# A change to a kernel

A Trainium2 kernel in raw Bass. Each change is traced through the code before it is run; then its result is given, and at the end why.

## The inputs

From the reference program:

~~~python
D_MODEL = 1024
BATCH = 1
SEQ = 256
DEPTH = 2
N_MIXERS = 4
D_FF = 2816
EPS = 1e-6
S5_GROUP = 16
S5_GROUPS = D_MODEL // S5_GROUP
S5_STATE = 64
DT_MIN = 1e-3
DT_MAX = 1e-1
CONV_W = 31
GM_CHUNK = 128
GM_E = 2 * D_MODEL
GM_HEADS = 8
HEAD_DIM = 64
AT_HEADS = D_MODEL // HEAD_DIM
PATTERNS = ((128, 1), (512, 4), (2048, 16))
N_PATTERNS = len(PATTERNS)
BLOCK = 128
NUM_BUCKETS = 32
MAX_DISTANCE = 2048
N_A_LAYERS = DEPTH // 2
N_B_LAYERS = DEPTH - N_A_LAYERS
ALPHA = (2.0 * DEPTH) ** 0.25
BETA = (8.0 * DEPTH) ** -0.25
LN_EPS = 1e-5
NEG_INF = -1e30
RET_HEADS = 4
RET_QK_DIM = D_MODEL // RET_HEADS
RET_V_DIM = 2 * D_MODEL // RET_HEADS
RET_CHUNK = 128
RET_IN = 2 * RET_HEADS * RET_QK_DIM + 2 * RET_HEADS * RET_V_DIM
NSA_HEADS = 16
NSA_GROUPS = 4
NSA_REP = NSA_HEADS // NSA_GROUPS
NSA_HEAD_DIM = D_MODEL // NSA_HEADS
N_BRANCH = 3
CMP_STRIDE = 16
CMP_LEN = 2 * CMP_STRIDE
CMP_HIDDEN = 256
SLC_BLOCK = 64
SLC_TOPK = 16
WINDOW = 512
Q_BLOCK = 128
PEER_HEADS = 8
def setup_inputs(seed=0):
    out = dict(first_inputs(seed))
    for name, value in second_inputs(seed + 1).items():
        if name != "x":
            out[name + "_2"] = value
    return out
def setup_inputs(seed=0):
    import zlib
    import numpy as np
    out = dict(_drawn_inputs(seed))
    spreads = {}
    factors = {'s5_a_re': 200.0,
     's5_b_glu': 8.0,
     'cv_b_in': 6.198,
     'cv_dw_b': 3.854,
     'cv_ln_b': 6.541,
     'cv_b_out': 4.499,
     'ada_b_2': 3.247,
     'kv_ada_b_2': 29.218,
     'cmp_pe_2': 8.0,
     'cmp_b1_2': 64.0,
     's5_a_im': 15.884,
     's5_log_dt': 15.933,
     's5_b_re': 23.762,
     's5_b_im': 24.406,
     's5_c_re': 23.658,
     's5_c_im': 24.693}
    for name, (base, spread) in spreads.items():
        noise = np.random.default_rng([zlib.crc32(name.encode()), seed]).standard_normal(out[name].shape)
        drawn = base * np.exp(spread * noise) if base else spread * noise
        out[name] = jnp.asarray(drawn.astype(out[name].dtype))
    for name, factor in factors.items():
        out[name] = (out[name] * factor).astype(out[name].dtype)
    return out
~~~

## The kernel

This version passes the check below. Parts that the changes do not touch are left out, as marked.

~~~python
from contextlib import ExitStack, contextmanager
import numpy as np
import concourse.bass as bass
from concourse import mybir
ALU = mybir.AluOpType
ACT = mybir.ActivationFunctionType
AX = mybir.AxisListType
F32 = mybir.dt.float32
F32R = mybir.dt.float32r
U32 = mybir.dt.uint32
I32 = mybir.dt.int32
P = 128
D = 1024
KC = D // P
T = 256
TT = T // P
FF = 2816
TILE = 1024
RING = 4
HALVES = 4
HALF = TILE // 2
# ... lines 22 to 25 left out
GROUPS, STATE, GH = 64, 64, 16
ST = GROUPS * STATE // P
TAPS = 31
RH, RDK, RDV = 4, 256, 512
NG, NR, HD = 4, 4, 64
NH = NG * NR
# ... lines 32 to 38 stand in the diff
_at = 0
for _name, _n in (("norm_pre", 6 * KC), ("s5_d", KC), ("s5_b_glu", KC), ("cv_b_in", 2 * KC), ("cv_dw", TAPS * KC),
                  ("cv_dw_b", KC), ("cv_ln_g", KC), ("cv_ln_b", KC), ("c", KC), ("cmp_b1", 4), ("cmp_pe", 32)):
    COLS[_name] = _at
    _at += _n
NCOLS = _at
# ... lines 45 to 48 left out
class Kernel:
    pass
class Ring:
    def __init__(self, k, total):
        self.k, self.total = k, total
        self.landed = [k.nc.alloc_semaphore(f"landed{j}") for j in range(RING)]
# ... lines 55 to 57 left out
        self.early = k.nc.alloc_semaphore("early")
        self.issued = self.next = self.n_early = 0
    def take(self, n):
        first = self.next
        self.next += n
        return first
# ... lines 64 to 67 left out
    def wait_split(self, pe, n, half, i=0):
        pe.wait_ge(self.lo_done, 2 * n + half + 1 + 2 * RING * i)
    def wait_used(self, eng, n, more=0):
        eng.wait_ge(self.used, 2 * n + 2 + 2 * more)
    def split_hi(self, act, n, i=0):
        act.wait_ge(self.landed[n % RING], 16 * (n // RING + 1) + 16 * i)
        for half in range(2):
            if not known(i) or n >= 2:
                act.wait_ge(self.used, 2 * n + half - HALVES + 1 + 2 * RING * i)
            act.activation(self.part(n, half, 0), self.raw(n, half), ACT.Copy).then_inc(self.hi_done, 1)
    def split_lo(self, v, n, i=0):
        for half in range(2):
            v.wait_ge(self.hi_done, 2 * n + half + 1 + 2 * RING * i)
            v.tensor_tensor(self.part(n, half, 1), self.raw(n, half), self.part(n, half, 0).bitcast(F32),
                            ALU.subtract).then_inc(self.lo_done, 1)
    def stream(self, sp, early=()):
        for dst, src in early:
            sp.dma_start(dst, src).then_inc(self.early, 16)
            self.n_early += 16
        end = min(self.total, self.next + RING)
        n = self.issued
        def load(n, i=0):
            if not known(i) or n >= RING:
                sp.wait_ge(self.lo_done, 2 * (n - RING) + 2 + 2 * RING * i)
            sp.dma_start(self.k.ring[:, n % RING, :], self.k.dram["wts"][n + i * RING]).then_inc(self.landed[n % RING], 16)
# ... lines 93 to 105 left out
        if early:
            sp.wait_ge(self.early, self.n_early)
@contextmanager
def stage(k, names):
    nc = k.nc
    k.stages += 1
    sems = {n: nc.alloc_semaphore(f"{n}_{k.stages}") for n in names.split()}
    with nc.Block(no_gpsimd_drain=True) as block:
        yield sems, block
    nc.clear_and_free_semaphores(list(sems.values()))
    nc.all_engine_barrier()
class Steps:
    def __init__(self, eng, sem):
        self.eng, self.sem, self.n = eng, sem, 0
# ... lines 120 to 127 left out
def known(v):
    return isinstance(v, int)
def rounds(eng, n, unroll, body):
# ... lines 131 to 137 left out
        first = full * unroll
    else:
        first = unroll
# ... lines 141 to 145 left out
def bc(ap, shape):
    return ap.broadcast_to(shape)
def to_columns(k, rms=None, mod=None):
    with stage(k, "squared rooted normed turned dve hi") as (s, block):
        @block.sync
        def _(sp):
            k.w.stream(sp)
        @block.scalar
        def _(act):
# ... lines 155 to 160 left out
            for kp in range(4):
                act.wait_ge(s["turned"], kp + 1)
                for kc in (2 * kp, 2 * kp + 1):
                    at = (kc % 2) * T
                    scale = col(k, "norm_pre", rms * KC + kc) if rms is not None else 1.0
                    act.activation(k.hT[:, 0, kc, :], k.ps[:, 4 + kp, at:at + T], ACT.Copy, scale=scale).then_inc(s["hi"], 1)
        @block.vector
        def _(v):
# ... lines 169 to 177 left out
            else:
                sc, sh = mod
                for tt in range(TT):
                    st.link(v.scalar_tensor_tensor(k.tmp[:, tt, :], sc, 1.0, k.x[:, tt, :], ALU.add, ALU.mult))
                    v.tensor_tensor(k.tmp[:, tt, :], k.tmp[:, tt, :], sh, ALU.add).then_inc(s["normed"], 1)
            for kc in range(KC):
                v.wait_ge(s["hi"], kc // 2 * 2 + 2)
                at = (kc % 2) * T
                scale = col(k, "norm_pre", rms * KC + kc) if rms is not None else 1.0
# ... lines 187 to 189 left out
        def _(pe):
            pe.wait_ge(s["normed"], TT)
            for kp in range(4):
# ... lines 193 to 196 left out
                last.then_inc(s["turned"], 1)
def rows_to_columns(k, src):
    with stage(k, "turned hi") as (s, block):
        @block.sync
        def _(sp):
            k.w.stream(sp)
        @block.tensor
        def _(pe):
            for c2 in range(KC // 2):
                for c in (2 * c2, 2 * c2 + 1):
                    for tt in range(TT):
                        at = (c % 2) * T + tt * P
                        last = pe.transpose(k.ps[:, 4 + c2, at:at + P], src[:, tt, c * P:(c + 1) * P], k.ident[:, :])
                last.then_inc(s["turned"], 1)
        two = lambda ap: ap.rearrange("p (c t) -> p c t", c=2)
        @block.scalar
        def _(act):
            for c2 in range(KC // 2):
                act.wait_ge(s["turned"], c2 + 1)
                act.activation(k.hT[:, 0, 2 * c2:2 * c2 + 2, :], two(k.ps[:, 4 + c2, :]), ACT.Copy).then_inc(s["hi"], 1)
        @block.vector
        def _(v):
            for c2 in range(KC // 2):
                v.wait_ge(s["hi"], c2 + 1)
                v.tensor_tensor(k.hT[:, 1, 2 * c2:2 * c2 + 2, :], two(k.ps[:, 4 + c2, :]),
                                k.hT[:, 0, 2 * c2:2 * c2 + 2, :].bitcast(F32), ALU.subtract)
def split_columns(k, src, n=KC):
    with stage(k, "hi") as (s, block):
        dst = [part(k, p, n, src.shape[2]) for p in range(2)]
        @block.sync
        def _(sp):
            k.w.stream(sp)
        @block.scalar
        def _(act):
            for h in range(2):
                c = slice(h * n // 2, (h + 1) * n // 2)
                act.activation(dst[0][:, c], src[:, c], ACT.Copy).then_inc(s["hi"], 1)
        @block.vector
        def _(v):
            for h in range(2):
                c = slice(h * n // 2, (h + 1) * n // 2)
                v.wait_ge(s["hi"], h + 1)
                v.tensor_tensor(dst[1][:, c], src[:, c], dst[0][:, c].bitcast(F32), ALU.subtract)
# ... lines 240 to 243 left out
        last = pe.matmul(out, a(x), b(y), start=start and x + y == 0, stop=stop and x == 1)
    return last
def residual_rms(k, row, coef, bias_row=None):
    with stage(k, "g_in b_in squared rooted dve biased") as (s, block):
        @block.sync
        def _(sp):
            sp.dma_start(k.row[:, 0, :], k.dram["rows"][ROWS[row]]).then_inc(s["g_in"], 16)
            if bias_row:
                sp.dma_start(k.row[:, 1, :], k.dram["rows"][ROWS[bias_row]]).then_inc(s["b_in"], 16)
            k.w.stream(sp)
# ... lines 254 to 289 left out
def residual_ln(k, gate, ln_g, ln_b, early=()):
    with stage(k, "g_in b_in rooted eps_in dve") as (s, block):
        @block.sync
        def _(sp):
            sp.dma_start(k.row[:, 0, :], k.dram["rows"][ROWS[ln_g]]).then_inc(s["g_in"], 16)
            sp.dma_start(k.row[:, 1, :], k.dram["rows"][ROWS[ln_b]]).then_inc(s["b_in"], 16)
            k.w.stream(sp, early)
        @block.scalar
        def _(act):
            act.wait_ge(s["eps_in"], 1)
            act.activation(k.stat[:, 34:36], k.stat[:, 32:34], ACT.Sqrt).then_inc(s["rooted"], 1)
# ... lines 301 to 331 left out
def splitting(k, block, first, n, after=None, act_first=None):
# ... lines 333 to 344 left out
    def _(v):
        def tile(f, j, i):
            k.w.split_lo(v, first + j, i)
        rounds(v, n, RING, tile)
def column_product(k, pe, n, out, i=0):
    for half in range(2):
# ... lines 351 to 356 left out
def row_product(k, pe, n, out, lhsT, start, stop, i=0):
    for half in range(2):
        k.w.wait_split(pe, n, half, i)
        for tt in range(TT):
            last = products(pe, out(tt, half), lambda lo: lhsT(lo, tt), lambda lo: k.w.part(n, half, lo), start, stop)
        last.then_inc(k.w.used, 1)
def project_columns(k, n, evacuate, early=()):
    first = k.w.take(n)
    with stage(k, "stored") as (s, block):
        @block.sync
        def _(sp):
            k.w.stream(sp, early)
        @block.tensor
        def _(pe):
            def tile(f, j, i):
                if not known(f) or f >= 4:
                    pe.wait_ge(s["stored"], f - 3)
                column_product(k, pe, first + j, k.ps[:, 4 + j % 4, 0:T], i)
            rounds(pe, n, RING, tile)
        def after(act, f):
            k.w.wait_used(act, first + f)
            evacuate(act, f, k.ps[:, 4 + f % 4, 0:T]).then_inc(s["stored"], 1)
        splitting(k, block, first, n, after)
def project_rows(k, groups=1, evacuate=None, start=True, stop=True):
    n = KC * groups
    first = k.w.take(n)
    with stage(k, "stored") as (s, block):
        @block.sync
        def _(sp):
            k.w.stream(sp)
        @block.tensor
        def _(pe):
            for f in range(n):
                g, kc = f // KC, f % KC
                if g >= 2 and kc == 0:
                    pe.wait_ge(s["stored"], 4 * (g - 1))
# ... lines 393 to 395 left out
        def after(act, f):
            if f % KC == KC - 1:
                g = f // KC
                k.w.wait_used(act, first + f)
                for tt in range(TT):
                    for half in range(2):
                        evacuate(act, g, tt, half, k.ps[:, 4 * (g % 2) + 2 * tt + half, :]).then_inc(s["stored"], 1)
        splitting(k, block, first, n, after if evacuate else None)
MOD_SEMS = "m_bias m_out m_stored"
class Modulation:
    def __init__(self, k, first_row, ng, scratch, bank, s):
        self.k, self.row, self.ng, self.s = k, first_row, ng, s
        self.first = k.w.take(KC * ng)
        self.n = KC * ng
        self.bias = scratch[0:ng, 0:D]
        self.kept = scratch[P - 32:P - 31, 0:D]
        self.bank = bank
    def load(self, sp):
        sp.dma_start(self.bias, self.k.dram["mod_bias"][self.row:self.row + self.ng, :]).then_inc(self.s["m_bias"], 16)
# ... lines 415 to 431 left out
    def keep(self, act, g):
# ... lines 433 to 437 left out
        for half in range(2):
            act.activation(self.kept[:, half * HALF:(half + 1) * HALF], k.ps[p, self.bank + half, :],
                           ACT.Copy).then_inc(self.s["m_out"], 1)
        act.wait_ge(self.s["m_out"], 2 * (g + 1))
        act.dma_start(k.mod_rows[self.row + g:self.row + g + 1, :], self.kept).then_inc(self.s["m_stored"], 16)
    def scalar(self, act, begin=0, end=None):
        end = self.n if end is None else end
        for f in range(begin, end):
            if f >= 2 and (f - 2) % KC == KC - 1:
                self.keep(act, (f - 2) // KC)
            self.k.w.split_hi(act, self.first + f)
        if end == self.n:
            self.keep(act, self.ng - 1)
            act.wait_ge(self.s["m_stored"], 16 * self.ng)
    def gpsimd(self, pool):
# ... lines 453 to 461 stand in the diff
    steady = first + 2 * ups
    BODY = 4
    with stage(k, "activated multiplied gated_hi gated") as (s, block):
        @block.sync
        def _(sp):
            k.w.stream(sp, early)
        def turns(i):
            return i * (BODY * per // RING)
        @block.tensor
        def _(pe):
            def up(f, bank, n, i):
                if not known(f) or f >= 4:
                    pe.wait_ge(s["multiplied"], f - 3)
                for u in range(ups):
                    column_product(k, pe, n + u, k.ps[:, 4 + bank, u * T:(u + 1) * T], turns(i))
            def down(f, buf, n, i, start=False, stop=False):
                pe.wait_ge(s["gated"], f + 1)
                row_product(k, pe, n, lambda tt, half: k.ps[:, 2 * tt + half, :],
                            lambda lo, tt: k.gatedT[:, buf, lo, tt * P:(tt + 1) * P], start, stop, turns(i))
# ... lines 481 to 487 stand in the diff
            for f in (items - 2, items - 1):
                down(f, f % 2, first + n_tiles - items + f, 0, stop=f == items - 1)
        def splits(eng, split, post):
            for n in range(2 * ups):
                split(eng, first + n, 0)
# ... lines 493 to 497 left out
            rounds(eng, items - 2, BODY, one)
            post(items - 1, items - 1)
# ... lines 500 to 502 left out
        def _(act):
            def item(f, j):
                if known(f) and f == 0:
                    k.w.wait_used(act, first + ups - 1)
                elif known(f) and f == 1:
                    k.w.wait_used(act, first + 2 * ups - 1)
                else:
                    k.w.wait_used(act, steady + ups - 1 - 2 * per, f * per)
                if not known(f) or f >= 2:
                    act.wait_ge(s["gated"], f - 1)
                act.activation(k.acted[:, j % 2, :], k.ps[:, 4 + j % 4, 0:T], func).then_inc(s["activated"], 1)
            splits(act, k.w.split_hi, item)
        @block.vector
        def _(v):
            def item(f, j):
                v.wait_ge(s["activated"], f + 1)
                v.tensor_tensor(k.acted[:, j % 2, :], k.acted[:, j % 2, :], factor(f, j % 4), ALU.mult).then_inc(s["multiplied"], 1)
            splits(v, k.w.split_lo, item)
        @block.gpsimd
        def _(pool):
            def item(f, j, i):
# ... lines 524 to 526 left out
                pool.tensor_tensor(k.gatedT[:, j % 2, 0, :], k.acted[:, j % 2, :], bc(k.iota[:, 0:1], [P, T]),
                                   ALU.subtract).then_inc(s["gated_hi"], 1)
                pool.wait_ge(s["gated_hi"], f + 1)
                pool.tensor_tensor(k.gatedT[:, j % 2, 1, :], k.acted[:, j % 2, :], k.gatedT[:, j % 2, 0, :].bitcast(F32),
                                   ALU.subtract).then_inc(s["gated"], 1)
            rounds(pool, items, BODY, item)
def ffn(k, i, j, early=()):
# ... lines 534 to 536 left out
def s5(k):
# ... lines 538 to 560 left out
    with stage(k, "loaded dt_exp mag_exp red sines zeroed dve " + MOD_SEMS) as (s, block):
        mod = Modulation(k, 0, 4, k.g2[:, :], 6, s)
        @block.sync
        def _(sp):
            for n, (dst, src) in enumerate(((par[:, A_RE, :], k.dram["s5_par"][0]), (par[:, A_IM, :], k.dram["s5_par"][1]),
                                            (par[:, DT, :], k.dram["s5_par"][2]), (b_re, k.dram["s5_bc"][0]), (b_im, k.dram["s5_bc"][1]),
                                            (c_re, k.dram["s5_bc"][2]), (c_im, k.dram["s5_bc"][3]))):
                sp.dma_start(dst, src).then_inc(s["loaded"], 16)
            mod.load(sp)
            k.w.stream(sp)
        @block.tensor
        def _(pe):
            mod.tensor(pe)
        @block.scalar
        def _(act):
# ... lines 576 to 581 left out
            act.activation(par[:, SINH, :], par[:, RED, :], ACT.Sin, scale=0.5).then_inc(s["sines"], 1)
            mod.scalar(act)
        @block.gpsimd
        def _(pool):
            for m in (*bx, *cx):
                pool.memset(m, 0.0).then_inc(s["zeroed"], 1)
            mod.gpsimd(pool)
        @block.vector
        def _(v):
# ... lines 591 to 643 left out
            for n in range(8):
                m = 1 << n
                cb, sb = (bc(q(a).unsqueeze(2), [P, ST, m]) for a in (pc, psn))
                lo, hi = slice(0, m), slice(m, 2 * m)
# ... lines 648 to 663 left out
    with stage(k, "turned bT_in") as (s, block):
        @block.sync
        def _(sp):
            k.w.stream(sp)
        @block.tensor
        def _(pe):
            for n in range(2):
                for c in range(KC):
                    last = pe.transpose(k.ps[:, 2 * n + c // 4, (c % 4) * P:(c % 4 + 1) * P],
                                        bx[n][:, 4 * c:4 * c + 4, :].rearrange("p s h -> p (s h)"), k.ident[:, :])
                last.then_inc(s["turned"], 1)
        @block.vector
        def _(v):
            for n in range(2):
                v.wait_ge(s["turned"], n + 1)
                v.tensor_copy(bT[n], k.ps[:, 2 * n:2 * n + 2, :].rearrange("p b (c m) -> p (b c) m", m=P))
    with stage(k, "bu_ready bu_read dve zed back pool read y_ready y_read gel") as (s, block):
        @block.sync
        def _(sp):
            k.w.stream(sp)
        @block.tensor
        def _(pe):
            def bu(t):
                c, j = t // 4, t % 4
                rows = slice(32 * j, 32 * j + 32)
# ... lines 689 to 710 left out
        def _(v):
            st = Steps(v, s["dve"])
            for t in range(ST):
                v.wait_ge(s["bu_ready"], t + 1)
                cb, sb = (bc(x[:, t, :].unsqueeze(1), [P, 2, T]) for x in (cosT, sinT))
# ... lines 716 to 733 left out
        def _(pool):
            for t in range(ST):
                v = pool
                v.wait_ge(s["zed"], t + 1)
                cb, sb = (bc(x[:, t, :].unsqueeze(1), [P, 2, T]) for x in (cosT, sinT))
# ... lines 739 to 751 left out
        def _(act):
            for c in range(KC):
                act.wait_ge(s["y_ready"], 4 * c + 4)
                act.activation(yT[:, c, :], uT[:, c, :], ACT.Copy, scale=col(k, "s5_d", c)).then_inc(s["gel"], 1)
                act.wait_ge(s["gel"], c + 1)
                act.activation(cy[:, c, :], k.ps[:, c % 2, 0:T], ACT.Copy).then_inc(s["y_read"], 1)
    with stage(k, "sum") as (s, block):
        @block.vector
        def _(v):
            v.tensor_tensor(yT, yT, cy, ALU.add).then_inc(s["sum"], 1)
        @block.scalar
        def _(act):
            act.wait_ge(s["sum"], 1)
            act.activation(yT, yT, ACT.Gelu_apprx_tanh)
    split_columns(k, yT)
    project_columns(k, KC, lambda act, f, ps: act.activation(uT[:, f, :], ps, ACT.Sigmoid, bias=col(k, "s5_b_glu", f)))
    with stage(k, "gated") as (s, block):
        @block.vector
        def _(v):
            v.tensor_tensor(yT, yT, uT, ALU.mult).then_inc(s["gated"], 1)
# ... lines 772 to 774 left out
def conv(k):
# ... lines 776 to 790 left out
    with stage(k, "dve tap mean_in centred squared_ var_in rooted normed " + MOD_SEMS) as (s, block):
        mod = Modulation(k, 4, 5, k.g2[:, :], 6, s)
        @block.sync
        def _(sp):
            mod.load(sp)
            k.w.stream(sp)
        @block.gpsimd
        def _(pool):
            mod.gpsimd(pool)
        @block.vector
        def _(v):
# ... lines 802 to 816 left out
            v.tensor_tensor(z, z, mean, ALU.subtract).then_inc(s["centred"], 1)
# ... lines 818 to 823 left out
            v.tensor_tensor(z, z, bc(rstd.unsqueeze(1), [P, KC, T]), ALU.mult).then_inc(s["normed"], 1)
# ... lines 825 to 836 left out
        def _(act):
            mod.scalar(act)
            act.wait_ge(s["dve"], 4)
            act.activation(sd, sd, ACT.Sqrt).then_inc(s["rooted"], 1)
            act.wait_ge(s["normed"], 1)
            for f in range(KC):
                act.activation(sq[:, f, :], z[:, f, :], ACT.Silu, scale=col(k, "cv_ln_g", f), bias=col(k, "cv_ln_b", f))
# ... lines 844 to 848 left out
def retention(k):
# ... lines 850 to 858 left out
    half = view(22528, 8, T)
    prob = view(24576, 2, 384)
    to_columns(k, mod=(mod_row(k, 1), mod_row(k, 0)))
    project_columns(k, 16, lambda act, f, ps: act.activation(raw[:, f, :], ps, ACT.Copy))
    def store(act, g, tt, h, ps):
        cols = slice((g % 2) * 1024 + h * 512, (g % 2) * 1024 + h * 512 + 512)
        if g < 2:
            return act.activation(val[:, tt, cols], ps, ACT.Copy)
        return act.activation(gate[:, tt, cols], ps, ACT.Silu)
    project_rows(k, 4, store)
    with stage(k, "loaded dve scored decayed summed st mv eps_in rooted done_ scaled") as (s, block):
        @block.sync
        def _(sp):
            sp.dma_start(dec, k.dram["decay"]).then_inc(s["loaded"], 16)
            sp.dma_start(rope, k.dram["rope"]).then_inc(s["loaded"], 16)
            k.w.stream(sp)
        @block.vector
        def _(v):
# ... lines 877 to 882 left out
            cb, sb = (bc(rope[:, n, :].unsqueeze(1), [P, 8, T]) for n in range(2))
# ... lines 884 to 890 left out
            for h in range(RH):
                v.wait_ge(s["scored"], h + 1)
# ... lines 893 to 918 left out
        def _(act):
            for h in range(RH):
                act.wait_ge(s["eps_in"], h + 1)
                act.activation(k.stat[:, 34:36], k.stat[:, 32:34], ACT.Sqrt).then_inc(s["rooted"], 1)
        @block.tensor
        def _(pe):
            pe.wait_ge(s["scaled"], 1)
            def score(h):
# ... lines 927 to 934 left out
                last.then_inc(s["scored"], 1)
# ... lines 936 to 952 left out
def peer(k, layer, sc, sh):
# ... lines 954 to 963 left out
    ci = big[:, 20224:20480].bitcast(U32).rearrange("p (t h n) -> p t h n", t=TT, h=PH)
    ca = big[:, 20480:20736].bitcast(U32).rearrange("p (t h n) -> p t h n", t=TT, h=PH)
    caf = big[:, 20736:20992].rearrange("p (t h n) -> p t h n", t=TT, h=PH)
    pick = big[:, 20992:21760].rearrange("p (w t m) -> p w t m", w=3, t=TT)
    sm = big[:, 21760:21792]
# ... lines 969 to 988 stand in the diff
            for tt in range(TT):
                for g in range(4):
                    if tt:
                        pe.wait_ge(s["stored"], g + 1)
                    for c in range(4 * g, 4 * g + 4):
# ... lines 994 to 1001 stand in the diff
                    last = pe.transpose(k.ps[:, w, tt * P:(tt + 1) * P], pick[:, w, tt, :], k.ident[:, :])
            last.then_inc(s["turned"], 1)
        @block.scalar
        def _(act):
            for n in range(8):
# ... lines 1007 to 1018 stand in the diff
            def best16(rows):
                for r, vo, io in rows:
                    st.done(v.max(vo[:, 0:8], r))
                st.wait()
                for r, vo, io in rows:
                    st.done(v.max_index(io[:, 0:8], vo[:, 0:8], r))
                st.wait()
                for r, vo, io in rows:
                    st.done(v.match_replace(r, vo[:, 0:8], r, -3.0e38))
                st.wait()
                for r, vo, io in rows:
# ... lines 1030 to 1034 left out
            for tt in range(TT):
                v.wait_ge(s["stored"], 4 * tt + 4)
# ... lines 1037 to 1048 left out
            v.tensor_tensor(cvf, cvf, bc(sm[:, 0:16].unsqueeze(2), [P, TT * PH, PTOP]), ALU.subtract).then_inc(s["maxed"], 1)
            for side, (op, n) in enumerate(((ALU.logical_shift_right, 4), (ALU.bitwise_and, 15))):
                st.link(v.tensor_scalar(ca, ci, n, None, op))
                st.link(v.tensor_copy(caf, ca))
                for tt in range(TT):
                    st.done(v.tensor_tensor(eq[:, tt], bc(caf[:, tt].unsqueeze(3), [P, PH, PTOP, PTOP]),
                                            bc(k.iota[:, 0:PTOP].unsqueeze(1).unsqueeze(1), [P, PH, PTOP, PTOP]), ALU.is_equal))
                st.wait()
                for tt in range(TT):
                    rows = sif[:, tt].rearrange("p (h c) n -> p c h n", c=2)[:, side]
                    st.done(v.tensor_tensor(eq[:, tt], eq[:, tt], bc(rows.unsqueeze(2), [P, PH, PTOP, PTOP]), ALU.mult))
                st.wait()
                for tt in range(TT):
                    st.done(v.tensor_reduce(pick[:, side, tt, :].rearrange("p (h a) -> p h a", h=PH), eq[:, tt], AX.X, ALU.add))
                st.wait()
            v.wait_ge(s["exped"], 1)
            st.link(v.tensor_reduce(sm[:, 16:32], cvf, AX.X, ALU.add))
            st.link(v.reciprocal(sm[:, 16:32], sm[:, 16:32]))
            v.tensor_tensor(pick[:, 2].rearrange("p t (h n) -> p (t h) n", h=PH), cvf,
# ... lines 1068 to 1077 stand in the diff
        def second(eng, g, b, qs):
            for q in qs:
                t = g * 4 + q
                last = eng.tensor_scalar(one2[:, b, q, :], k.iota[:, :], pick_at(1, t), pick_at(2, t), ALU.is_equal, ALU.mult)
            return last
        @block.vector
        def _(v):
            def group(g, j, i):
                b = j % 2
                if not known(g) or g >= 2:
                    v.wait_ge(s["scattered"], g - 1)
                t4 = k.pickT[:, 0, 4 * g:4 * g + 4] if known(g) else k.pickT[:, 0, bass.ds(g * 4, 4)]
# ... lines 1090 to 1096 stand in the diff
                b = j % 2
                if not known(g) or g >= 2:
                    pool.wait_ge(s["scattered"], g - 1)
                second(pool, g, b, ON_GPSIMD).then_inc(s["second_p"], 1)
            for g in range(groups):
                group(g, g % 4, 0)
        @block.tensor
        def _(pe):
            def group(g, j, i):
# ... lines 1106 to 1113 stand in the diff
                last.then_inc(s["scattered"], 1)
            rounds(pe, groups, 4, group)
# ... lines 1116 to 1128 stand in the diff
    blk = big[:, 2048:3968].rearrange("p (c m n) -> p c m n", c=2, m=16)
    hid = big[:, 4096:4336].rearrange("p (c h n) -> p c h n", c=2, h=2)
    hidv = big[:, 4608:5632].rearrange("p (h g r n) -> p h g r n", h=2, g=NG, r=NR)
    w2k = big[:, 5632:5888].rearrange("p (h n) -> p h n", h=2)
    w2v = big[:, 5888:6016].rearrange("p (h n) -> p h n", h=2)
    mod = lambda j: big[:, 26624 + 1024 * j:27648 + 1024 * j]
    to_columns(k, mod=(mod(1), mod(0)))
    def keep(act, f, ps):
        if f < 8:
            act.activation(kvs[0:64, f, :], ps[0:64, 0:T], ACT.Copy)
            return act.activation(kvs[64:128, f, 0:T - 1], ps[64:128, 1:T], ACT.Copy)
        return act.activation(k.kT[:, f - 8, :], ps, ACT.Copy)
    project_columns(k, 16, keep, early)
    first = k.w.take(4)
    with stage(k, "blocked") as (s, block):
        @block.sync
        def _(sp):
            k.w.stream(sp)
# ... lines 1147 to 1163 left out
        def _(v):
            for c in range(2):
                for m in range(16):
                    v.tensor_scalar(blk[:, c, m, :].rearrange("p (g n) -> p g n", g=NG),
                                    kvs[:, 4 * c:4 * c + 4, 2 * m:2 * m + CS * (NCMP - 1) + 1:CS],
                                    col(k, "cmp_pe", 16 * c + m), None, ALU.add).then_inc(s["blocked"], 1)
    split_columns(k, blk.rearrange("p c m n -> p (c m) n"), 32)
    first = k.w.take(8)
    NB = NG * NCMP
    with stage(k, "w2_in gelued spread zeroed multiplied kept") as (s, block):
        @block.sync
        def _(sp):
            sp.dma_start(w2k, k.dram["cmp_w2k"]).then_inc(s["w2_in"], 16)
            sp.dma_start(w2v, k.dram["cmp_w2v"]).then_inc(s["w2_in"], 16)
            k.w.stream(sp)
# ... lines 1179 to 1204 left out
        def _(act):
            for f in range(8):
                k.w.split_hi(act, first + f)
            for c in range(2):
                k.w.wait_used(act, first + 4 * c + 3)
                for h in range(2):
                    act.activation(hid[:, c, h, :], k.ps[:, 2 * c + h, 0:NB], ACT.Gelu_apprx_tanh,
                                   bias=col(k, "cmp_b1", 2 * c + h)).then_inc(s["gelued"], 1)
# ... lines 1213 to 1231 left out
def nsa(k):
# ... lines 1233 to 1246 left out
    to_columns(k, mod=(mod_row(k, 1), mod_row(k, 0)))
    project_columns(k, KC, lambda act, f, ps: act.activation(qT[:, f, :], ps, ACT.Copy, scale=float(HD) ** -0.5))
    first = k.w.take(1)
    with stage(k, "loaded") as (s, block):
        @block.sync
        def _(sp):
            sp.dma_start(mask, k.dram["mask"]).then_inc(s["loaded"], 16)
            sp.dma_start(cmask, k.dram["cmask"]).then_inc(s["loaded"], 16)
            sp.wait_ge(s["loaded"], 32)
            k.w.stream(sp)
# ... lines 1257 to 1271 left out
    for qt in range(TT):
# ... lines 1273 to 1276 left out
        with stage(k, "scored dve maxed exped picked turned kept") as (s, block):
            @block.sync
            def _(sp):
                k.w.stream(sp)
            @block.tensor
            def _(pe):
# ... lines 1283 to 1287 left out
                last.then_inc(s["scored"], 1)
                pe.wait_ge(s["picked"], 1)
# ... lines 1290 to 1292 left out
                last.then_inc(s["turned"], 1)
            @block.vector
            def _(v):
# ... lines 1296 to 1298 left out
                v.wait_ge(s["scored"], 1)
# ... lines 1300 to 1305 left out
                v.tensor_tensor(c, c, bc(cst[:, 0:16].unsqueeze(2), [P, NH, NCMP]), ALU.subtract).then_inc(s["maxed"], 1)
                v.wait_ge(s["exped"], 1)
# ... lines 1308 to 1311 left out
                v.tensor_tensor(c, c, bc(cst[:, 48:64].unsqueeze(2), [P, NH, NCMP]), ALU.mult).then_inc(s["picked"], 1)
                v.wait_ge(s["turned"], 1)
                v.tensor_copy(csT, k.ps[:, 5, :].rearrange("p (g q) -> p g q", g=NG))
            @block.scalar
            def _(act):
                act.wait_ge(s["maxed"], 1)
                act.activation(cs[:, :, 0:NCMP], cs[:, :, 0:NCMP], ACT.Exp).then_inc(s["exped"], 1)
        with stage(k, "scored dve minned exped weighed turned back summed stored") as (s, block):
            @block.sync
            def _(sp):
                k.w.stream(sp)
            two = lambda ap: ap[:, 0:2 * nk].rearrange("p (b n) -> p b n", b=2)
            @block.tensor
            def _(pe):
                def score(h):
# ... lines 1327 to 1332 left out
                    last.then_inc(s["scored"], 1)
                def turn(h):
# ... lines 1335 to 1339 left out
                    last.then_inc(s["turned"], 1)
                def values(h):
                    r, g, j = slice(64 * (h % 2), 64 * (h % 2) + 64), h // NR, h % NR
                    pe.wait_ge(s["back"], h + 1)
                    if h >= 4 and h % 2 == 0:
                        pe.wait_ge(s["stored"], h // 2 - 1)
# ... lines 1346 to 1362 left out
            def _(v):
                st = Steps(v, s["dve"])
                def head_max(h):
                    v.wait_ge(s["scored"], h + 1)
                    if h >= 2:
                        v.wait_ge(s["exped"], 2 * (h - 1))
# ... lines 1369 to 1371 left out
                def head_weigh(h):
                    v.wait_ge(s["exped"], 2 * (h + 1))
                    st.link(v.reciprocal(small[:, h % 2, 6:8], small[:, h % 2, 4:6]))
                    st.link(v.tensor_tensor(small[:, h % 2, 8:10], small[:, h % 2, 6:8], gate[:, 1:3, h], ALU.mult))
                    if h >= 2:
                        v.wait_ge(s["turned"], h - 1)
                    v.tensor_tensor(two(pr[:, h % 2]), two(pr[:, h % 2]),
                                    bc(small[:, h % 2, 8:10].unsqueeze(2), [P, 2, nk]), ALU.mult).then_inc(s["weighed"], 1)
                def head_back(h):
                    v.wait_ge(s["turned"], h + 1)
# ... lines 1382 to 1392 left out
            def _(act):
                for h in range(NH + 3):
                    if h < NH:
                        act.wait_ge(s["minned"], h + 1)
                        if h >= 2:
                            act.wait_ge(s["turned"], h - 1)
                        for b in range(2):
                            act.activation(pr[:, h % 2, b * nk:(b + 1) * nk], sm[:, h % 2, b * nk:(b + 1) * nk], ACT.Exp,
                                           bias=small[:, h % 2, 2 + b:3 + b],
                                           accum_out=small[:, h % 2, 4 + b:5 + b]).then_inc(s["exped"], 1)
                    if h >= 3 and h % 2 == 0:
                        act.wait_ge(s["summed"], h - 2)
                        act.activation(oT[:, h // 2 - 2, qs], k.ps[:, (h // 2) % 2, 0:P], ACT.Copy).then_inc(s["stored"], 1)
# ... lines 1406 to 1408 left out
def build(nc, dram, out, total):
    with ExitStack() as ctx:
        def sb(name, shape, dt=F32):
            return ctx.enter_context(nc.sbuf_tensor(name, shape, dt))
        k = Kernel()
        k.nc, k.stages, k.dram = nc, 0, dram
        k.ring = sb("ring", [P, RING, TILE])
        k.x = sb("x", [P, TT, D])
        k.hT = sb("hT", [P, 2, KC, T], F32R)
        k.parts = sb("parts", [P, HALVES, 2, HALF], F32R)
        k.tmp = sb("tmp", [P, TT, D])
        k.big_t = sb("big", [P, PK * T])
        k.big = k.big_t[:, :]
        k.g2 = sb("g2", [P, D])
        k.cols = sb("cols", [P, NCOLS])
        k.ident = sb("ident", [P, P])
        k.iota = sb("iota", [P, P])
        k.acted = sb("acted", [P, 2, T])
        k.gatedT = sb("gatedT", [P, 2, 2, T], F32R)
        k.pickT = sb("pickT", [P, 3, T])
        k.stat = sb("stat", [P, 40])
        k.c2 = sb("c2", [P, 2, KC], F32R)
        k.ps = ctx.enter_context(nc.psum_tensor("ps", [P, 8, 512], F32))
        k.row = k.big[:, 24576:26624].rearrange("p (a n) -> p a n", a=2)
        k.w = Ring(k, total)
        k.mod_rows = nc.dram_tensor("mod_rows", (14, D), F32).ap()
        k.kT = k.big[:, 16384:18432].rearrange("p (c t) -> p c t", c=8)
        k.val = k.big[:, 15360:16384].rearrange("p (c n) -> p c n", c=TT)
        k.kcT = k.big[:, 15104:15164]
        k.vc = k.big[:, 14848:15104]
        with stage(k, "in_ silu hi") as (s, block):
            @block.scalar
            def _(act):
                act.wait_ge(s["in_"], 64)
                act.activation(k.stat[:, 0:KC], k.cols[:, COLS["c"]:COLS["c"] + KC], ACT.Silu).then_inc(s["silu"], 1)
                act.wait_ge(s["silu"], 1)
                act.activation(k.c2[:, 0, :], k.stat[:, 0:KC], ACT.Copy).then_inc(s["hi"], 1)
            @block.vector
            def _(v):
                v.wait_ge(s["hi"], 1)
                v.tensor_tensor(k.c2[:, 1, :], k.stat[:, 0:KC], k.c2[:, 0, :].bitcast(F32), ALU.subtract)
            @block.sync
            def _(sp):
                sp.dma_start(k.x[:, :, :], k.dram["x_in"].rearrange("(a p) n -> p a n", p=P)).then_inc(s["in_"], 16)
                sp.dma_start(k.cols[:, :], k.dram["cols_in"]).then_inc(s["in_"], 16)
                sp.dma_start(k.ident[:, :], k.dram["ident_in"]).then_inc(s["in_"], 16)
                sp.dma_start(k.iota[:, :], k.dram["iota_in"]).then_inc(s["in_"], 16)
                k.w.stream(sp)
                sp.wait_ge(s["in_"], 64)
# ... lines 1458 to 1472 left out
            def _(sp):
                sp.dma_start(out.rearrange("(a p) n -> p a n", p=P), k.x[:, :, :]).then_inc(s["out_done"], 16)
                sp.wait_ge(s["out_done"], 16)
# ... lines 1476 to 1481 left out
def weave(ups, downs):
    out = [u[f] for f in range(2) for u in ups]
    for g in range(len(downs) - 2):
        out += [u[g + 2] for u in ups] + [downs[g]]
    return out + [downs[-2], downs[-1]]
def lay_out(a):
    tiles = []
    mod_tiles = np.concatenate([row_tiles(w) for w in (a["ada_w_2"][0], a["kv_ada_w_2"], a["ada_w_2"][1])])
    def ffn_tiles(i, j):
        tiles.extend(weave([column_tiles(a["ffn_w1"][i, j]), column_tiles(a["ffn_w3"][i, j])], row_tiles(a["ffn_w2"][i, j])))
    def peer_tiles(layer):
        tiles.extend(column_tiles(a["peer_w_q_2"][layer]))
# ... lines 1494 to 1500 stand in the diff
    tiles.extend(column_tiles(a["s5_w_glu"][0]))
    tiles.extend(row_tiles(a["s5_w_out"][0]))
    ffn_tiles(0, 1)
    ffn_tiles(1, 0)
    tiles.extend(column_tiles(a["cv_w_in"][0]))
    tiles.extend(mod_tiles[4 * KC:9 * KC])
    tiles.extend(row_tiles(a["cv_w_out"][0]))
    ffn_tiles(1, 1)
    tiles.extend(column_tiles(a["ret_w_in_2"][0][:, :2048]))
    tiles.extend(row_tiles(a["ret_w_in_2"][0][:, 2048:]))
    tiles.extend(row_tiles(a["ret_w_o_2"][0]))
# ... lines 1512 to 1532 left out
    rows = [a["norm_post"].reshape(6, D), a["cv_b_out"].reshape(1, D)]
    mod_bias = np.concatenate([a["ada_b_2"][0].reshape(6, D), a["kv_ada_b_2"].reshape(2, D), a["ada_b_2"][1].reshape(6, D)])
    rows += [a[n][l, j].reshape(1, D) for l in range(2) for j in range(2) for n in ("ln_g_2", "ln_b_2")]
    rows = np.concatenate(rows)
# ... lines 1537 to 1582 left out
~~~

## The check

Each version is built for the chip and then run in the instruction-level simulator with its race detector on. The run must end, and the outputs must be finite and agree with the reference within bounds. A version can fail by a data race, a semaphore race, a deadlock, NaN or inf, wrong values, a read of memory that it has not written, or a refusal by the build. The simulator fills memory that was never written with NaN and refuses most reads of bytes that still belong to an earlier tile.

## Change 1, to the kernel above

~~~diff
--- before.py
+++ after.py
@@ -32,7 +32,8 @@
 CS, CL, CHID = 16, 32, 256
 NCMP = T // CS - 1
 PH, PK, PTOP = 8, 128, 16
-ON_VECTOR, ON_GPSIMD = (0, 1, 2), (3,)
+ON_VECTOR, ON_GPSIMD, ON_SCALAR = (0,), (1,), (2, 3)
+HELD = (0, 40)
 FFN_TILES = 3 * (FF // P)
 PEER_TILES = 2 * PK
 COLS = {}
@@ -453,9 +454,68 @@
         def tile(f, j, i):
             self.k.w.split_lo(pool, self.first + j, i)
         rounds(pool, self.n, RING, tile)
+HELD_SEMS = "h_stored"
+class HeldUps:
+    def __init__(self, k, n, func, dst, bank, s):
+        self.k, self.n, self.func, self.dst, self.bank, self.s = k, n, func, dst, bank, s
+        self.first = k.w.take(n)
+    def tensor(self, pe):
+        def item(f, j, i):
+            if not known(f) or f >= 2:
+                pe.wait_ge(self.s["h_stored"], f - 1)
+            column_product(self.k, pe, self.first + j, self.k.ps[:, self.bank + j % 2, 0:T], i)
+        rounds(pe, self.n, RING, item)
+    def store(self, act, f):
+        self.k.w.wait_used(act, self.first + f)
+        act.activation(self.dst[:, f, :], self.k.ps[:, self.bank + f % 2, 0:T], self.func).then_inc(self.s["h_stored"], 1)
+    def scalar(self, act, begin, end):
+        for f in range(begin, end):
+            self.k.w.split_hi(act, self.first + f)
+            if f >= 1:
+                self.store(act, f - 1)
+        if end == self.n:
+            self.store(act, self.n - 1)
+    def gpsimd(self, pool):
+        def item(f, j, i):
+            self.k.w.split_lo(pool, self.first + j, i)
+        rounds(pool, self.n, RING, item)
+def held_downs(k, items, src):
+    first = k.w.take(items)
+    with stage(k, "gated_hi gated") as (s, block):
+        @block.sync
+        def _(sp):
+            k.w.stream(sp)
+        @block.tensor
+        def _(pe):
+            def item(f, j, i):
+                pe.wait_ge(s["gated"], f + 1)
+                row_product(k, pe, first + j, lambda tt, half: k.ps[:, 2 * tt + half, :],
+                            lambda lo, tt: k.gatedT[:, j % 2, lo, tt * P:(tt + 1) * P], known(f) and f == 0, False, i)
+            rounds(pe, items, RING, item)
+        @block.scalar
+        def _(act):
+            def item(f, j, i):
+                k.w.split_hi(act, first + j, i)
+            rounds(act, items, RING, item)
+        @block.vector
+        def _(v):
+            def item(f, j, i):
+                k.w.split_lo(v, first + j, i)
+            rounds(v, items, RING, item)
+        @block.gpsimd
+        def _(pool):
+            def item(f, j, i):
+                if not known(f) or f >= 2:
+                    k.w.wait_used(pool, first - 2, f)
+                a = src(f)
+                pool.tensor_tensor(k.gatedT[:, j % 2, 0, :], a, bc(k.iota[:, 0:1], [P, T]), ALU.subtract).then_inc(s["gated_hi"], 1)
+                pool.wait_ge(s["gated_hi"], f + 1)
+                pool.tensor_tensor(k.gatedT[:, j % 2, 1, :], a, k.gatedT[:, j % 2, 0, :].bitcast(F32),
+                                   ALU.subtract).then_inc(s["gated"], 1)
+            rounds(pool, items, RING, item)
 def mod_loads(k, dst, first, n):
     return [(dst(j), bc(k.mod_rows[first + j:first + j + 1, :], [P, D])) for j in range(n)]
-def gated_mlp(k, items, ups, func, factor, early=()):
+def gated_mlp(k, items, ups, func, factor, early=(), start=True):
     per = ups + 1
     n_tiles = per * items
     first = k.w.take(n_tiles)
@@ -481,7 +541,7 @@
             def both(g, j, i):
                 n = steady + j * per
                 up(g + 2, (j + 2) % 4, n, i)
-                down(g, j % 2, n + ups, i, start=known(g) and g == 0)
+                down(g, j % 2, n + ups, i, start=start and known(g) and g == 0)
             up(0, 0, first, 0)
             up(1, 1, first + ups, 0)
             rounds(pe, items - 2, BODY, both)
@@ -969,20 +1029,21 @@
     W = big.rearrange("p (i t) -> p i t", i=PK)
     one1 = k.tmp[:, 0, :].rearrange("p (g q i) -> p g q i", g=2, q=4)
     one2 = k.tmp[:, 1, :].rearrange("p (g q i) -> p g q i", g=2, q=4)
+    held, func = HELD[layer], ACT.Gelu_apprx_tanh
     to_columns(k, mod=(sc, sh))
     project_columns(k, 16, lambda act, f, ps: act.activation(qT[:, f, :], ps, ACT.Copy))
-    with stage(k, "keys_in scored stored dve maxed exped picked turned " + MOD_SEMS) as (s, block):
-        mod = Modulation(k, 9, 5, k.tmp[:, 0, :], 6, s) if layer == 0 else None
+    with stage(k, "keys_in scored stored dve maxed exped picked turned "
+               + (HELD_SEMS if held else MOD_SEMS)) as (s, block):
+        beside = HeldUps(k, held, func, W[:, PK - held:, :], 6, s) if held else Modulation(k, 9, 5, k.tmp[:, 0, :], 6, s)
         @block.sync
         def _(sp):
             sp.dma_start(keys, k.dram["peer_keys"][layer]).then_inc(s["keys_in"], 16)
-            if mod:
-                mod.load(sp)
+            if not held:
+                beside.load(sp)
             k.w.stream(sp)
         @block.gpsimd
         def _(pool):
-            if mod:
-                mod.gpsimd(pool)
+            beside.gpsimd(pool)
         @block.tensor
         def _(pe):
             pe.wait_ge(s["keys_in"], 16)
@@ -994,8 +1055,7 @@
                         last = pe.matmul(k.ps[:, g, (c % 4) * P:(c % 4 + 1) * P], qT[:, c, tt * P:(tt + 1) * P],
                                          keys[:, c, :], start=True, stop=True)
                     last.then_inc(s["scored"], 1)
-            if mod:
-                mod.tensor(pe)
+            beside.tensor(pe)
             pe.wait_ge(s["picked"], 1)
             for w in range(3):
                 for tt in range(TT):
@@ -1007,12 +1067,10 @@
                 act.wait_ge(s["scored"], n + 1)
                 act.activation(sc_[:, n // 4, 4 * (n % 4):4 * (n % 4) + 4, :].rearrange("p c n -> p (c n)"),
                                k.ps[:, n % 4, :], ACT.Copy).then_inc(s["stored"], 1)
-            if mod:
-                mod.scalar(act, 0, 4 * KC)
+            beside.scalar(act, 0, 4 * KC)
             act.wait_ge(s["maxed"], 1)
             act.activation(cv, cv, ACT.Exp).then_inc(s["exped"], 1)
-            if mod:
-                mod.scalar(act, 4 * KC)
+            beside.scalar(act, 4 * KC, beside.n)
         @block.vector
         def _(v):
             st = Steps(v, s["dve"])
@@ -1068,10 +1126,15 @@
                             bc(sm[:, 16:32].unsqueeze(2), [P, TT * PH, PTOP]), ALU.mult).then_inc(s["picked"], 1)
             v.wait_ge(s["turned"], 1)
             v.tensor_copy(k.pickT[:, :, :], k.ps[:, 0:3, 0:T])
+            v.tensor_scalar(k.acted[:, :, :], k.ps[:, 1:3, 0:T], -1.0, None, ALU.mult)
     groups = T // 4
     def pick_at(row, t):
         return k.pickT[:, row, t:t + 1] if known(t) else k.pickT[:, row, bass.ds(t, 1)]
-    with stage(k, "first second_v second_p scattered act_stored") as (s, block):
+    def negated_at(row, t):
+        return k.acted[:, row, t:t + 1] if known(t) else k.acted[:, row, bass.ds(t, 1)]
+    def tokens(g, rows):
+        return W[:, rows, 4 * g:4 * g + 4] if known(g) else W[:, rows, bass.ds(g * 4, 4)]
+    with stage(k, "first second_v second_p second_a far scattered act_stored weighted") as (s, block):
         @block.sync
         def _(sp):
             k.w.stream(sp)
@@ -1090,7 +1153,17 @@
                 v.tensor_tensor(one1[:, b], bc(k.iota[:, :].unsqueeze(1), [P, 4, P]), bc(t4.unsqueeze(2), [P, 4, P]),
                                 ALU.is_equal).then_inc(s["first"], 1)
                 second(v, g, b, ON_VECTOR).then_inc(s["second_v"], 1)
+                if held and (not known(g) or g >= 2):
+                    weigh(g - 2, (j - 2) % 4)
+            def weigh(g, j):
+                v.wait_ge(s["act_stored"], g + 1)
+                dst = tokens(g, slice(PK - held, PK))
+                v.tensor_tensor(dst, dst, k.ps[:, j, :].rearrange("p (q i) -> p i q", q=4)[:, PK - held:, :],
+                                ALU.mult).then_inc(s["weighted"], 1)
             rounds(v, groups, 4, group)
+            if held:
+                for g in (groups - 2, groups - 1):
+                    weigh(g, g % 4)
         @block.gpsimd
         def _(pool):
             def group(g, j, i):
@@ -1106,8 +1179,9 @@
                 b = j % 2
                 pe.wait_ge(s["second_v"], g + 1)
                 pe.wait_ge(s["second_p"], g + 1)
+                pe.wait_ge(s["second_a"], g + 1)
                 if not known(g) or g >= 4:
-                    pe.wait_ge(s["act_stored"], g - 3)
+                    pe.wait_ge(s["weighted" if held else "act_stored"], g - 3)
                 for q in range(4):
                     last = pe.matmul(k.ps[:, j, q * P:(q + 1) * P], one2[:, b, q, :], one1[:, b, q, :],
                                      start=True, stop=True)
@@ -1116,13 +1190,29 @@
         @block.scalar
         def _(act):
             def group(g, j, i):
+                b = j % 2
+                if not known(g) or g >= 2:
+                    act.wait_ge(s["scattered"], g - 1)
+                for q in ON_SCALAR:
+                    act.activation(one2[:, b, q, :], k.iota[:, :], ACT.Abs, bias=negated_at(0, g * 4 + q)).then_inc(s["far"], 1)
+                act.wait_ge(s["far"], (g + 1) * len(ON_SCALAR))
+                for q in ON_SCALAR:
+                    t = g * 4 + q
+                    last = act.activation(one2[:, b, q, :], one2[:, b, q, :], ACT.Relu, bias=pick_at(2, t), scale=negated_at(1, t))
+                last.then_inc(s["second_a"], 1)
+                if not known(g) or g >= 1:
+                    store(g - 1, (j - 1) % 4)
+            def store(g, j):
                 act.wait_ge(s["scattered"], g + 1)
-                dst = W[:, :, 4 * g:4 * g + 4] if known(g) else W[:, :, bass.ds(g * 4, 4)]
-                act.activation(dst, k.ps[:, j, :].rearrange("p (q i) -> p i q", q=4), ACT.Copy).then_inc(s["act_stored"], 1)
+                act.activation(tokens(g, slice(0, PK - held)), k.ps[:, j, :].rearrange("p (q i) -> p i q", q=4)[:, 0:PK - held, :],
+                               ACT.Copy).then_inc(s["act_stored"], 1)
             rounds(act, groups, 4, group)
+            store(groups - 1, (groups - 1) % 4)
     def weight(f, b):
         return W[:, f, :] if known(f) else big[:, bass.ds(f * T, T)]
-    gated_mlp(k, PK, 1, ACT.Gelu_apprx_tanh, weight)
+    if held:
+        held_downs(k, held, lambda f: weight(f + PK - held, 0))
+    gated_mlp(k, PK - held, 1, func, weight, start=not held)
 def shared_kv(k, early):
     big = k.big
     kvs = big[:, 0:2048].rearrange("p (c t) -> p c t", c=8)
@@ -1494,7 +1584,11 @@
         if layer == 0:
             tiles.extend(mod_tiles[9 * KC:])
         u = a["peer_u_2"][layer].reshape(PK, PK, KC, P).transpose(0, 3, 2, 1).reshape(PK, P, TILE)
-        tiles.extend(weave([u], a["peer_v_2"][layer].reshape(PK, PK, TILE)))
+        v = a["peer_v_2"][layer].reshape(PK, PK, TILE)
+        n = PK - HELD[layer]
+        tiles.extend(u[n:])
+        tiles.extend(v[n:])
+        tiles.extend(weave([u[:n]], v[:n]))
     ffn_tiles(0, 0)
     tiles.extend(column_tiles(a["s5_w_in"][0]))
     tiles.extend(mod_tiles[:4 * KC])
~~~

### Trace

1. The hunks in order.
- Constants: the four token slots of a group become vector (0,), gpsimd (1,), scalar (2, 3); `HELD = (0, 40)`.
- `HeldUps`: up-products beside the top-k work, banks 6 and 7, semaphore `h_stored`, output into W.
- `held_downs`: 40 down tiles through `gatedT` into banks 0 to 3.
- `gated_mlp`: a `start` argument.
- `peer` first stage: `beside` replaces `mod`; a negated copy goes to `k.acted`.
- Scatter stage: semaphores `second_a`, `far`, `weighted`; scalar builds two rows of `one2`, stores one group late; vector weighs the last 40 rows.
- Tail: `held_downs`, then 88 items. `lay_out`: u[n:], v[n:], weave.

2. Slots. (0,), (1,), (2, 3) cover q = 0..3 once each, so `one2[:, b, 0:4]` is fully written. PE now has waits on `second_v`, `second_p` and `second_a`, one per writer. `one1` is covered by `second_v`, which follows it on vector. The vector queue order alone does not prove completion of `first`; the left-out lines around it are as before the change.

3. `HeldUps` counts, layer 1: n = 40. PE f = 0, 1 do not wait; f = 2 waits `h_stored` ≥ 1, which is store 0, the reader of bank 6; f = 39 waits 38, store 37, bank 7. Store uses f % 2 and PE j % 2, equal because the unroll is 4.
Could scalar and PE wait on each other? At f scalar runs `split_hi(f)`, whose second half needs used ≥ 2n − 2, meaning tiles to f−2 done. PE tile f−2 needs store f−4, issued in scalar's trip f−3. Then store f−1 needs PE tile f−1, which needs store f−3, issued in trip f−2. No cycle. Trips 0..31 run first, then the `maxed` wait, then 32..39 and store 39.

4. The `maxed` wait: vector reaches it from `stored` and its own chain, `stored` being 8 scalar copies before `beside.scalar`. PE scores come before `beside.tensor`. Vector needs nothing from `HeldUps`, so scalar resumes. PE's `picked` wait follows all 40 tiles, and scalar can finish them after `exped`.

5. PSUM in that stage: scores banks 0 to 3, held products 6 and 7, transposes 0 to 2. Scalar reads bank 6 or 7 only after `used` and PE rewrites only after `h_stored`. No pair shares a bank unordered.

6. Does W[:, 88:] overlap live scratch? It begins at 88 × 256 = 22528. Printed scratch: `ci` from 20224 up to `sm` ending 21792. The definitions of `qT`, `keys`, `sc_`, `eq` and the candidates are left out. Sized from their uses, they come to 4096 + 2048 + 4096 + 4096 + 4096 + 1536 + 256 = 20124 or so. Correction: that sum is 20224, exactly the start of `ci`, so the scratch appears packed below 21792. `sc`, `sh` may lie higher, but `to_columns` has read them two stages earlier, behind barriers. Nothing printed in the stage touches 22528 upward besides the stores.

7. Tile order. Layer 1 consumes 16 query tiles, 40 `HeldUps`, 40 `held_downs`, then 3-free weave of 88 ups and 88 downs: 16 + 80 + 176 = 272 = 16 + `PEER_TILES`. `lay_out` extends u[88:], v[88:], weave(u[:88], v[:88]) in that order. For layer 0, u[128:] is empty and the modulation tiles stay first. Each stage calls `k.w.stream(sp)` after its `take`, so loads reach next + RING.

8. The new negation: `v.tensor_scalar(k.acted[:, :, :], k.ps[:, 1:3, 0:T], -1.0, ...)`. One PSUM input, fp32, shape [P, 2, 256] on both sides. It reads after `turned`, and only reads banks that the previous copy also only reads. `acted` is next written in `gated_mlp`, after barriers. Row 0 is minus the second index, row 1 minus the weight.

9. Arithmetic of the scalar rows. The Trainium skill's ScalarE page gives `func(scale * in + bias)` as one fused multiply-add, with bias and scale as immediates or [128,1] pointers. Abs gives |iota − idx| = d. Relu gives relu(−w·d + w). At d = 0 it is w; at d = 1 exactly 0; beyond, negative, so 0. This requires w ≥ 0: `pick[:, 2]` is exp times a reciprocal of a positive sum, so it holds. The result equals `is_equal` times weight. Operands are SBUF, legal.
Same-engine dependency: Abs increments `far` twice per group; the wait is (g + 1) × 2, at g = 0: 2, g = 63: 128. The in-place Relu therefore reads finished data.

10. Reuse of `one2`: scalar at g ≥ 2 waits `scattered` ≥ g − 1, meaning PE finished group g − 2, the same b. Closed for queues 2 and 3 as for 0 and 1.

11. Scatter banks, layer 1. At g = 4 PE waits `weighted` ≥ 1. Weigh 0 ran in vector's group 2, after `act_stored` ≥ 1. So bank 0 has been read by scalar, then vector, then is rewritten; scalar and vector reads of one bank are also ordered. Bank for weigh in group j is (j − 2) % 4, for store (j − 1) % 4: at j = 0 they are 2 and 3, right for g − 2 and g − 1.
Cycle check at g = 30: PE needs weigh 26, in vector group 28. That needs store 26, in scalar group 27, after `scattered` 27. Each of these dependencies goes to an earlier group. Tail: scalar stores 63, vector weighs 62 and 63. Layer 0 waits `act_stored` instead, with `weighted` unused and no `weigh`.

12. Register-held g: `tokens(g - 2, ...)` becomes `bass.ds((g - 2) * 4, 4)`. The first four trips appear to be known integers by `rounds`, whose body is partly left out; g − 2 is never negative as the guard is g ≥ 2. `weigh` multiplies dst [P, 40, 4] by one PSUM operand [P, 40, 4]. Held row i = 88 + f matches u[88 + f], so dst is gelu(u) times its weight.

13. `held_downs`. Pool at f = 2 waits used ≥ 2(first − 2) + 2 + 4 = 2·first + 2, tile `first` done, which frees `gatedT[0]`. At f = 39 it asks tile first + 37. `gated_hi` ≥ f + 1 orders the subtraction, `gated` ≥ f + 1 orders PE. The source is `weight(f + 88, 0)`, written by vector a stage earlier. Pool touches SBUF only.

14. Accumulation. `known(f) and f == 0` gives a start once per bank 0 to 3; each output fills its bank, so no other group is cleared. `gated_mlp` with start False adds to the same banks, and its ups use 4 to 7. The Trainium skill's PSUM page says a matmul without `first_mm` adds where the bit is set, which it is. For layer 0, start stays True.

15. `gated_mlp` with 88: items − 2 = 86 leaves remainder 2 in units of 4, as 126 did; the last downs use f % 2 and `first + n_tiles - items + f`, i.e. first + 174 and 175. Its wait on `steady` comes from `first`. It holds.

16. Weighing: no fault found. The riskiest access is vector's read-modify of W beside scalar's store from the same bank, closed by `v.wait_ge(s["act_stored"], g + 1)` and PE's wait on `weighted`. The remaining doubt is the left-out scratch offsets and `rounds`. The forecast is a pass.

Verdict before the run: it passes the check (chance of passing: 86 in 100).

### Result

The version passed the check.

## Why change 1 passed

A near version was refused by the build:

~~~text
AssertionError: ran out of SBUF while allocating tensor pickT (dt.float32[128, 5, 256]); need 5120B, have 3360B (base=225984, top=229344)
  line 1672, in kernel: program(nc, _mybir, arrays)
  line 1665, in program: build(nc, dram, out, arrays["wts"].shape[0])
  line 1516, in build: k.pickT = sb("pickT", [P, 5, T])
  line 1500, in sb: return ctx.enter_context(nc.sbuf_tensor(name, shape, dt))
~~~

From that version to this one:

~~~diff
--- before.py
+++ after.py
@@ -1126,9 +1126,11 @@
                             bc(sm[:, 16:32].unsqueeze(2), [P, TT * PH, PTOP]), ALU.mult).then_inc(s["picked"], 1)
             v.wait_ge(s["turned"], 1)
-            v.tensor_copy(k.pickT[:, 0:3, :], k.ps[:, 0:3, 0:T])
-            v.tensor_scalar(k.pickT[:, 3:5, :], k.ps[:, 1:3, 0:T], -1.0, None, ALU.mult)
+            v.tensor_copy(k.pickT[:, :, :], k.ps[:, 0:3, 0:T])
+            v.tensor_scalar(k.acted[:, :, :], k.ps[:, 1:3, 0:T], -1.0, None, ALU.mult)
     groups = T // 4
     def pick_at(row, t):
         return k.pickT[:, row, t:t + 1] if known(t) else k.pickT[:, row, bass.ds(t, 1)]
+    def negated_at(row, t):
+        return k.acted[:, row, t:t + 1] if known(t) else k.acted[:, row, bass.ds(t, 1)]
     def tokens(g, rows):
         return W[:, rows, 4 * g:4 * g + 4] if known(g) else W[:, rows, bass.ds(g * 4, 4)]
@@ -1193,9 +1195,9 @@
                     act.wait_ge(s["scattered"], g - 1)
                 for q in ON_SCALAR:
-                    act.activation(one2[:, b, q, :], k.iota[:, :], ACT.Abs, bias=pick_at(3, g * 4 + q)).then_inc(s["far"], 1)
+                    act.activation(one2[:, b, q, :], k.iota[:, :], ACT.Abs, bias=negated_at(0, g * 4 + q)).then_inc(s["far"], 1)
                 act.wait_ge(s["far"], (g + 1) * len(ON_SCALAR))
                 for q in ON_SCALAR:
                     t = g * 4 + q
-                    last = act.activation(one2[:, b, q, :], one2[:, b, q, :], ACT.Relu, bias=pick_at(2, t), scale=pick_at(4, t))
+                    last = act.activation(one2[:, b, q, :], one2[:, b, q, :], ACT.Relu, bias=pick_at(2, t), scale=negated_at(1, t))
                 last.then_inc(s["second_a"], 1)
                 if not known(g) or g >= 1:
@@ -1514,5 +1516,5 @@
         k.acted = sb("acted", [P, 2, T])
         k.gatedT = sb("gatedT", [P, 2, 2, T], F32R)
-        k.pickT = sb("pickT", [P, 5, T])
+        k.pickT = sb("pickT", [P, 3, T])
         k.stat = sb("stat", [P, 40])
         k.c2 = sb("c2", [P, 2, KC], F32R)
~~~

The place most open to failure is the storage for the scalar engine's negated index and weight rows. The near version kept them in `pickT`, as `k.pickT[:, 3:5, :]`. The message reports `[128, 5, 256]` needing 5120 B with 3360 B left, 1760 B short. The rule comes from the message: the tensor must fit the remaining bytes. With `k.pickT = sb("pickT", [P, 3, T])` the need is 5 − 2 = 3 rows, 3072 B. The remaining 288 B hold `stat` (160 B) and `c2` (64 B).

The 2048 B of negated rows go into the existing `acted`, [P, 2, T], exactly two rows, by `v.tensor_scalar(k.acted[:, :, :], k.ps[:, 1:3, 0:T], -1.0, None, ALU.mult)`.

Borrowing `acted` is sound only if nobody else uses it meanwhile. It is written at the end of the top-k stage and read through `negated_at` in the scatter stage. The next writer is `gated_mlp`, behind the `nc.all_engine_barrier()` that ends each stage; `held_downs` never touches it. The rows match: `acted` row 0 is minus `ps` bank 1, row 1 minus bank 2, the former rows 3 and 4.

The trace in hindsight. The forecast was right. Step 8 decided it: it followed `acted` from the negation to its next writer, behind barriers. No added or enlarged SBUF tensor appears in the change, so no space sum was owed, though the trace never said that this reuse is what avoids the overflow.

Step 6 first wrote "= 20124 or so"; the listed terms total 20224, as the step itself then put right. Its sizes for `keys`, `sc_`, `eq` and the candidates are inferred from their uses, since their definitions are left out. Step 12 leans on the partly left-out `rounds`. Step 2 is wrong to speak of left-out lines around `first`: the engine code of the scatter stage is all printed, and no engine waits on `first`. For `one1` PE waits on `second_v`, which the vector queue increments after that write, and the check accepted this order. The pass settles these doubts for the checker; no run on a chip is shown. Step 16 named the weighing in W as riskiest; the near version points instead to where the negated rows live.

To carry over. When a change adds per-token operands to a kernel with little SBUF left, check in bytes whether they enlarge a tensor or borrow one. If borrowed, follow the borrowed tensor from its last old use to its new write, and from its last new read to its next old writer, and find the barrier or covering wait between each pair.
